# A change to a kernel

A Trainium2 kernel in Tile. Each change is traced through the code before it is run; then its result is given, and at the end why.

## The inputs

From the reference program:

~~~python
D_MODEL = 1024
BATCH = 1
SEQ = 1024
DEPTH = 1
HEAD_DIM = 64
A_HEADS = 8
B_HEADS = 8
IDX_HEADS = 8
IDX_DIM = 64
DILATED_PATTERNS = ((128, 1), (512, 4), (2048, 16))
TOPK_MAX = 256
D_A = A_HEADS * HEAD_DIM
D_B = B_HEADS * HEAD_DIM
D_FF = ((8 * D_MODEL + 767) // 768) * 256
ROPE_THETA = 10000.0
RMS_EPS = 1e-6
BLOCK = 128
ATTN_SCALE = HEAD_DIM ** -0.5
IDX_SCALE = (IDX_DIM ** -0.5) * (IDX_HEADS ** -0.5)
IN_SPLITS = (D_A, D_A, D_A, D_B, HEAD_DIM, HEAD_DIM, IDX_HEADS * IDX_DIM, IDX_DIM, IDX_HEADS, D_MODEL, D_MODEL)
IN_OFFSETS = tuple(int(o) for o in np.cumsum(IN_SPLITS)[:-1])
D_IN = int(sum(IN_SPLITS))
MLA_HEADS = 4
MLA_NOPE = 128
MLA_ROPE = 64
MLA_V = 128
Q_LORA = D_MODEL // 4
KV_LORA = D_MODEL // 8
MLA_QK = MLA_NOPE + MLA_ROPE
MLA_WIDTH = MLA_HEADS * MLA_V
DIFF_HEADS = 4
DIFF_D = 64
DIFF_V = 2 * DIFF_D
DIFF_QK_WIDTH = DIFF_HEADS * 2 * DIFF_D
DIFF_WIDTH = DIFF_HEADS * DIFF_V
MIX_WIDTH = MLA_WIDTH + DIFF_WIDTH
D_FF_2 = 4 * D_MODEL
def setup_inputs(seed=0):
    out = dict(first_inputs(seed))
    for name, value in second_inputs(seed + 1).items():
        if name != "x":
            out[name + "_2"] = value
    return out
def setup_inputs(seed=0):
    import zlib
    import numpy as np
    out = dict(_drawn_inputs(seed))
    spreads = {}
    factors = {'norm_mix': 4.861,
     'norm_ffn': 2.951,
     'attn_norm_w_2': 2.816,
     'q_a_norm_w_2': 8.0,
     'kv_a_norm_w_2': 8.0,
     'mla_q_norm_w_2': 8.0,
     'mla_k_norm_w_2': 8.0,
     'diff_q_norm_w_2': 5.674,
     'diff_k_norm_w_2': 6.226,
     'diff_out_norm_w_2': 41.178,
     'mlp_norm_w_2': 9.195}
    for name, (base, spread) in spreads.items():
        noise = np.random.default_rng([zlib.crc32(name.encode()), seed]).standard_normal(out[name].shape)
        drawn = base * np.exp(spread * noise) if base else spread * noise
        out[name] = __import__('jax').numpy.asarray(drawn.astype(out[name].dtype))
    for name, factor in factors.items():
        out[name] = (out[name] * factor).astype(out[name].dtype)
    return out
~~~

## The kernel

This version passes the check below. Parts that the changes do not touch are left out, as marked.

~~~python
import math
from contextlib import ExitStack
import numpy as np
import concourse.bass as bass
import concourse.tile as tile
from concourse import mybir
from concourse.masks import make_identity
F32 = mybir.dt.float32
F32R = mybir.dt.float32r
BF16 = mybir.dt.bfloat16
I32 = mybir.dt.int32
AF = mybir.ActivationFunctionType
ALU = mybir.AluOpType
AX = mybir.AxisListType
P = 128
T = 1024
NT = T // P
D = 1024
KD = D // P
# ... lines 20 to 22 left out
D_FF = 2816
D_FF2 = 4096
TOPK = 256
IDX_SCALE = (64 ** -0.5) * (8 ** -0.5)
MLA_SCALE = 192 ** -0.5
LAM_INIT = 0.8 - 0.6 * math.exp(0.0)
# ... lines 29 to 35 stand in the diff
    k, n = w.shape
    kc = k // P
    per = max(1, KD // kc)
    nc_ = n // P
    b = w.reshape(kc, P, nc_ // per, per, P).transpose(2, 1, 3, 0, 4)
    return np.ascontiguousarray(b.reshape(nc_ // per, P, per * kc * P))
def _down_tiles(w, groups):
    out = []
    for c0, n in groups:
        out.append(_tiles(w[c0 * P:(c0 + n) * P]))
# ... lines 46 to 52 left out
def _rope_cols(base, heads, width=HD, off=0, group=4):
    cols = []
    for g in range(heads // group):
        for half in range(2):
            for f in range(32):
                for h in range(group):
                    cols.append(base + (g * group + h) * width + off + half * 32 + f)
# ... lines 60 to 71 left out
def _constants():
# ... lines 73 to 82 left out
    mult = ((dist <= 128).astype(int) + ((dist % 4 == 0) & (dist <= 512))
            + ((dist % 16 == 0) & (dist <= 2048)))
    mult = np.where(dist >= 0, mult, 0)
    c["amask"] = np.where(mult > 0, 8.0 * np.log(np.maximum(mult, 1)), NEG).astype(f32)
    c["tri"] = np.where(np.arange(P)[None, :] <= p, 0.0, NEG).astype(f32)
# ... lines 88 to 105 left out
def prepare(inp):
# ... lines 107 to 110 left out
    pair = np.arange(32)
# ... lines 112 to 119 left out
    o["w_va"] = _v_tiles(w[:, 1024:1536])
# ... lines 121 to 135 left out
    rope = _rope_cols(0, 4, width=192, off=128)
# ... lines 137 to 162 left out
class Core:
    def __init__(self, ctx, tc):
        self.tc, self.nc, self.ctx = tc, tc.nc, ctx
        self.const = ctx.enter_context(tc.tile_pool(name="const", bufs=1))
        self.wpool = ctx.enter_context(tc.tile_pool(name="wpool", bufs=3))
        self.small = ctx.enter_context(tc.tile_pool(name="small", bufs=2))
        self.dram = ctx.enter_context(tc.tile_pool(name="dscr", bufs=1, space=bass.MemoryType.DRAM))
        self.psum_ctx = None
        self.banks(g=2, t=2, o=2)
# ... lines 172 to 176 left out
    def load_const(self, src, shape, name, dtype=F32):
# ... lines 178 to 180 left out
    def banks(self, **tags):
        if self.psum_ctx is not None:
            self.psum_ctx.close()
        self.psum_ctx = ExitStack()
        self.ctx.callback(self.psum_ctx.close)
        self.nbufs = tags
        self.psum = self.psum_ctx.enter_context(
            self.tc.tile_pool(name="psum", bufs=1, space=bass.MemoryType.PSUM))
    def g(self):
        return self.psum.tile([P, T], F32, name="g", tag="g", bufs=self.nbufs["g"])
    def bank(self, tag):
        return self.psum.tile([P, 512], F32, name=tag, tag=tag, bufs=self.nbufs[tag])
    def load_w(self, src, n=T):
# ... lines 194 to 201 left out
    def split(self, hi, lo, src, scale=None, eng=None):
        nc = self.nc
        if scale is None:
            nc.scalar.activation(hi, src, AF.Copy)
            (eng or nc.vector).tensor_sub(lo, src, hi.bitcast(F32))
        else:
            nc.scalar.activation(hi, src, AF.Copy, scale=scale)
            nc.vector.scalar_tensor_tensor(lo, src, scale, hi.bitcast(F32),
                                           op0=ALU.mult, op1=ALU.subtract)
    def gemm_steps(self, ps, terms, m=P, halves=(0, 1)):
        nc = self.nc
        last = len(terms) - 1
        for k, (wh, wl, xh, xl) in enumerate(terms):
# ... lines 215 to 223 left out
    def gemm(self, ps, terms, m=P):
        for _ in self.gemm_steps(ps, terms, m):
            pass
    def manual_pe(self):
        return self.tc.manual_schedule(engines={mybir.EngineType.PE})
    def chunk(self, src, xs):
        ps = self.g()
        for _ in self.chunk_steps(ps, src, xs):
            pass
        return ps
    def chunk_steps(self, ps, src, xs):
        hi, lo = self.load_w(src) if isinstance(src, bass.AP) else src
        return self.gemm_steps(ps, [(hi[:, k * P:(k + 1) * P], lo[:, k * P:(k + 1) * P], *xs[k])
                                    for k in range(KD)])
    def v_block(self, src, blk, xs):
        nc = self.nc
        ws = [self.load_w(src[blk * 2 + kh]) for kh in range(2)]
        for half in range(2):
            ps = self.g()
            for i in range(4):
                o = ps[:, i * 256:(i + 1) * 256]
                tk = slice((half * 4 + i) * P, (half * 4 + i + 1) * P)
                for k in range(KD):
                    hi, lo = ws[k // 4]
                    c = slice((k % 4) * 256, (k % 4 + 1) * 256)
                    xh, xl = xs[k]
                    nc.tensor.matmul(o, xh[:, tk], hi[:, c], start=(k == 0), stop=False)
                    nc.tensor.matmul(o, xl[:, tk], hi[:, c], start=False, stop=False)
                    nc.tensor.matmul(o, xh[:, tk], lo[:, c], start=False, stop=(k == KD - 1))
            yield half, ps
    def rsqrt_cols(self, out, src, scale):
        nc = self.nc
        n = src.shape[-1]
        v = self.small.tile([P, n], F32, name="rs_v", tag="rs_v")
        a = self.small.tile([P, n], F32, name="rs_a", tag="rs_a")
        nc.vector.tensor_scalar(v, src, scale, EPS, op0=ALU.mult, op1=ALU.add)
# ... lines 260 to 263 left out
        nc.vector.tensor_scalar(a, a, -0.5, 1.5, op0=ALU.mult, op1=ALU.add)
        nc.vector.tensor_mul(out, out, a)
    def col_sums(self, acc):
        ps = self.bank("t")
# ... lines 268 to 271 left out
    def row_sums(self, terms, m, pool):
        nc = self.nc
        row = pool.tile([4, T], F32, name="row", tag="row", bufs=1)
        for n in range(2):
            s = slice(n * 512, n * 512 + 512)
            ps = self.bank("o")
            for i, (sel, sq, rows) in enumerate(terms):
                nc.tensor.matmul(ps[:m], sel[:rows], sq[:rows, s], start=(i == 0),
                                 stop=(i == len(terms) - 1))
            nc.scalar.activation(row[:m, s], ps[:m], AF.Copy)
        out = self.bank("t")
# ... lines 283 to 286 left out
    def spread(self, cols, m=P, tag="o"):
        for n in range(2):
            ps = self.bank(tag)
            for i in range(4):
                self.nc.tensor.transpose(ps[:m, i * P:(i + 1) * P], cols(4 * n + i), self.ident)
            yield slice(n * 512, n * 512 + 512), ps[:m]
    def norm_rows(self, acc, rbc, scale, name):
        nc = self.nc
        rn = self.small.tile([P, NT], F32, name=name, tag=name, bufs=1)
        self.rsqrt_cols(rn, self.col_sums(acc), scale)
        for s, ps in self.spread(lambda t: rn[:, t:t + 1].to_broadcast([P, P])):
            nc.scalar.activation(rbc[:, s], ps, AF.Copy)
# ... lines 299 to 312 stand in the diff
            hi = pool.tile([P, T], F32R, name="sp_hi", tag=tag)
            lo = pool.tile([P, T], F32R, name="sp_lo", tag=tag)
            self.split(hi[:m], lo[:m], o[:m], scale=scale[i], eng=eng)
            nc.sync.dma_start(scr[i * m:(i + 1) * m, :], hi[:m].bitcast(F32))
            nc.sync.dma_start(scr[(2 + i) * m:(3 + i) * m, :], lo[:m].bitcast(F32))
    def load(self, view, pool, tag, bufs=None, n=T):
        t = pool.tile([P, T], F32R, name=tag, tag=tag, bufs=bufs)
        self.nc.sync.dma_start(t[:, :n].bitcast(F32), view)
        return t
    def load_twice(self, view, pool, tag, bufs=None):
        t = pool.tile([P, T], F32R, name=tag, tag=tag, bufs=bufs)
        self.nc.sync.dma_start(t[:64].bitcast(F32), view)
        self.nc.sync.dma_start(t[64:].bitcast(F32), view)
        return t
    def scores(self, s, w, t, terms):
        nc = self.nc
        for n0 in range(0, w, 512):
            n1 = min(n0 + 512, w)
            for i, (q, k) in enumerate(terms):
                nc.tensor.matmul(s[:, n0:n1], q[:, t * P:(t + 1) * P], k[:, n0:n1],
# ... lines 333 to 344 stand in the diff
        for b in range(2):
            for q in range(2):
                c = b * 256 + q * P
                nc.tensor.transpose(ps[:, c:c + P], tiles[q][:, (kb + b) * P:(kb + b + 1) * P],
                                    self.ident)
        hi = pool.tile([P, 512], F32R, name="pt_hi", tag="pth", bufs=3)
        lo = pool.tile([P, 512], F32R, name="pt_lo", tag="ptl", bufs=3)
        self.split(hi, lo, ps)
        return hi, lo
    def weighted(self, oc, tiles, nkb, vh, vl, pool):
        nc = self.nc
        for g in range(nkb // 2):
            hi, lo = self.transposed(tiles, 2 * g, pool)
            for b in range(2):
                c = slice(b * 256, b * 256 + 256)
                kb = 2 * g + b
                nc.tensor.matmul(oc, vh(kb), hi[:, c], start=(kb == 0), stop=False)
                if vl is not None:
                    nc.tensor.matmul(oc, vl(kb), hi[:, c], start=False, stop=False)
# ... lines 364 to 374 stand in the diff
                    tiles[pos][1]()
                    pos += 1
                last = n == len(job["groups"]) - 1
                waiting.append([group()] + ([job["done"]] if last else []))
                beyond = pos - sum(len(jobs[k]["scores"]) for k in range(i + 1))
                if pos < len(tiles) and beyond < ahead:
# ... lines 381 to 388 stand in the diff
        def scores(j, t):
            def emit():
                if "ops" not in state:
                    state["ops"] = load()
                q, khh, kll, _ = state["ops"]
                w, w2 = P * (t + 1), 256 * (j + 1)
                s = self.g()
                self.scores(s, w2, t, [(q, khh), (q, kll)])
                pr = pool.tile([P, T], F32, name="pr", tag="pr", bufs=8)
                if w < w2:
                    nc.gpsimd.memset(pr[:, w:w2], 0.0)
                self.masked_exp(pr, s, w, mask(t), den()[:, t, row0 // 64:row0 // 64 + 1])
                state[t] = pr
            return emit
        def group(j, g):
            def emit():
                v = state["ops"][3]
                hi, lo = self.transposed([state[2 * j], state[2 * j + 1]], 2 * g, pool)
                def products():
                    if j % 2 == 0 and g == 0:
                        state["o"] = self.bank("o")
# ... lines 410 to 418 left out
        def done(j):
            def emit():
                if j % 2 == 0:
                    return
                cs = slice((j - 1) * 256, (j + 1) * 256)
                o = state["o"]
                half = pool.tile([P, 512], F32, name="half", tag="half", bufs=2)
                hv = half[row0:row0 + 64]
                yv = y()[row0:row0 + 64, cs]
                nc.scalar.activation(hv, o[64:128], AF.Copy)
# ... lines 429 to 435 stand in the diff
                for j in range(NT // 2)]
    def finish_pair(self, y, den, hi, lo, pool):
        nc = self.nc
        di = self.small.tile([P, NT, 2], F32, name="dinv", tag="dinv")
        nc.vector.reciprocal(di, den)
# ... lines 441 to 448 stand in the diff
        ts = sorted(sc)
        n = len(ts)
        mk = lambda name, dt: self.small.tile([P, n], dt, name=name, tag=name, bufs=1)
        u, cand, x, thr, ge = (mk(nm, I32) for nm in ("tk_u", "tk_c", "tk_x", "tk_t", "tk_g"))
        cnt, need = mk("tk_n", F32), mk("tk_m", F32)
        sign = -(1 << 31)
# ... lines 455 to 458 left out
        def count(op):
            for i, t in reversed(list(enumerate(ts))):
# ... lines 461 to 463 left out
                if t >= 5:
                    nc.vector.tensor_scalar(junk[:, :w], sc[t], lim, None, op0=op)
                    nc.scalar.activation(junk[:, :w], junk[:, :w], AF.Copy, accum_out=cnt[:, i:i + 1])
                else:
                    nc.vector.tensor_scalar(junk[:, :w], sc[t], lim, None, op0=op, op1=ALU.add,
                                            accum_out=cnt[:, i:i + 1])
        for b in range(31, -1, -1):
            nc.vector.tensor_scalar(cand, u, (1 << b) if b < 31 else sign, None, op0=ALU.bitwise_or)
            threshold(cand)
            count(ALU.is_ge)
            nc.vector.tensor_scalar(ge, cnt, float(TOPK), None, op0=ALU.is_ge)
            nc.vector.copy_predicated(u, ge, cand)
            yield
        threshold(u)
        count(ALU.is_gt)
        nc.vector.tensor_scalar(need, cnt, -1.0, float(TOPK), op0=ALU.mult, op1=ALU.add)
        for i, t in enumerate(ts):
# ... lines 481 to 484 left out
            nc.vector.tensor_scalar(eq[:, :w], sc[t], lim, None, op0=ALU.is_equal)
            nc.vector.tensor_tensor_scan(run[:, :w], self.one.to_broadcast([P, w]), eq[:, :w], 0.0,
                                         op0=ALU.mult, op1=ALU.add)
            nc.vector.scalar_tensor_tensor(run[:, :w], run[:, :w], need[:, i:i + 1], eq[:, :w],
                                           op0=ALU.is_le, op1=ALU.mult)
            nc.vector.scalar_tensor_tensor(eq[:, :w], sc[t], lim, run[:, :w],
                                           op0=ALU.is_gt, op1=ALU.add)
            nc.vector.tensor_scalar(masks[t], eq[:, :w], -1.0, -NEG, op0=ALU.add, op1=ALU.mult)
            yield
    def add_down(self, src, groups, x_res, act_fn, done=None):
        base = 0
        for gi, (c0, n) in enumerate(groups):
            acts = [act_fn(c0 + i) for i in range(n)]
            per = KD // n
            for q in range(n):
                hi, lo = self.load_w(src[base + q])
                for j in range(per):
# ... lines 502 to 507 left out
                    if done is not None and gi == len(groups) - 1:
                        done(oc)
            base += n
def build(tc, I, out, dump=None, stop=99):
    dump = dump or (lambda name, ap: None)
    nc = tc.nc
    with ExitStack() as top:
        K = Core(top, tc)
        first_w = K.load_w(I["w_in"][0])
        vec = {n: K.load_const(I[n], I[n].shape, n) for n in
               ("norm_mix", "norm_ffn", "norm_final", "attn_norm_w_2", "mlp_norm_w_2",
                "q_a_norm_w_2", "kv_a_norm_w_2", "diff_out_norm_w_2", "gq", "gk", "gkr", "gdq", "gdk",
                "sel4", "hcol", "selk", "sel2", "tri")}
        tri = vec["tri"]
        def dscr(shape, name):
            return K.dram.tile(list(shape), F32, name=name)
        def pool(stack, name, bufs=1, side="left"):
            return stack.enter_context(tc.tile_pool(name=name, bufs=bufs, side=side))
        scr = {n: [dscr([512, T], f"{n}{g}") for g in range(2)] for n in ("qi", "qa", "ka", "qb")}
        scr_kx = dscr([256, T], "kx")
        scr_v = dscr([8, P, NT * P], "va")
        scr_ga = dscr([KD, P, T], "ga")
        scr_gb = dscr([KD, P, T], "gb")
        def head(name, h):
            return scr[name][h // 4].rearrange("(r h) t -> h r t", h=4)[h % 4]
        def kxhead(i):
            return scr_kx.rearrange("(r h) t -> h r t", h=2)[i]
        keep = ExitStack()
        mpool = pool(keep, "mask")
# ... lines 537 to 544 stand in the diff
                x = wk.tile([P, T], F32, name="x", tag="t")
                nc.sync.dma_start(x, I["xT"][k])
                h = up.tile([P, T], F32R, name=f"uh{k}")
                l = up.tile([P, T], F32R, name=f"ul{k}")
                K.split(h, l, x, scale=vec["norm_mix"][:, k:k + 1])
                if k == 0:
# ... lines 551 to 555 left out
                xs.append((h, l))
            win = I["w_in"]
            ps_kx = K.chunk(first_w, xs)
            rbc = up.tile([P, T], F32, name="rbc")
            rn = K.norm_rows(acc, rbc, 1.0 / D, "rn1")
            cr = up.tile([P, T], F32, name="cr")
            sr = up.tile([P, T], F32, name="sr")
            c2 = wk.tile([P, T], F32, name="c2", tag="t")
            s2 = wk.tile([P, T], F32, name="s2", tag="t")
# ... lines 565 to 587 stand in the diff
                    t = t4 * 4 + i
                    nc.tensor.transpose(pt[:, i * 72:(i + 1) * 72], vw[:72, t * P:(t + 1) * P],
                                        K.ident[:72, :72])
                pv = pt[:, :288].rearrange("p (t c) -> p t c", c=72)
                ts4 = slice(t4 * 4, t4 * 4 + 4)
                K.split(vb[:, ts4, :64], vb[:, ts4, 64:], pv[:, :, :64])
# ... lines 594 to 628 stand in the diff
                nc.scalar.activation(gt, ps, AF.Copy)
# ... lines 630 to 639 stand in the diff
            for t in range(FIRST_IDX_TILE):
# ... lines 641 to 675 stand in the diff
            return
        K.banks(g=2, t=3, o=1)
        yab = ExitStack()
        yp = pool(yab, "yab", side="right")
        ya = [(yp.tile([P, T], F32R, name=f"yah{c}"), yp.tile([P, T], F32R, name=f"yal{c}"))
              for c in range(4)]
        yb = [(yp.tile([P, T], F32R, name=f"ybh{c}"), yp.tile([P, T], F32R, name=f"ybl{c}"))
              for c in range(4)]
        with ExitStack() as ph:
            ap = pool(ph, "att1")
            st = pool(ph, "str1", 2)
            pp = pool(ph, "pr1", 4)
            am = ap.tile([P, 1920], F32, name="am")
            nc.sync.dma_start(am, I["amask"])
            shared = {}
            def head_jobs(which, h):
                c, i = h // 2, h % 2
                def load():
                    if which == 0:
                        return (K.load(head("qa", h), st, "q"), K.load_twice(head("ka", h)[:64], st, "khh"),
                                K.load_twice(head("ka", h)[64:], st, "kll"), K.load(scr_v[h], st, "v"))
                    if "k" not in shared:
                        shared["k"] = (K.load_twice(kxhead(0)[:64], st, "khh"),
                                       K.load_twice(kxhead(0)[64:], st, "kll"))
                    return (K.load(head("qb", h), st, "q"), *shared["k"], vb.rearrange("p t d -> p (t d)"))
# ... lines 701 to 706 left out
                den = lambda: lazy("den", lambda: K.small.tile([P, NT, 2], F32, name="den", tag="den"))
                after = (lambda: K.finish_pair(y(), den(), *(ya if which == 0 else yb)[c], pp)) if i else None
                mask = (lambda t: am[:, 896 - P * t:896 + P]) if which == 0 else (lambda t: bmask[t])
                return K.causal_jobs(load, mask, y, 64 * i, den, pp, after)
            with K.manual_pe():
# ... lines 712 to 714 left out
        keep.close()
        if stop <= 2:
            yab.close()
            return
        K.banks(g=2, t=2, o=2)
        mst = ExitStack()
        mp = pool(mst, "merge")
        mg = []
        with ExitStack() as ph:
            wk = pool(ph, "wk2", 2)
            for c2 in range(KD // 2):
                wa = K.load_w(I["w_up_a"][c2])
                wb = K.load_w(I["w_up_b"][c2])
                for j in range(2):
                    c = 2 * c2 + j
                    parts = []
                    for w, ys, sg in ((wa, ya, scr_ga), (wb, yb, scr_gb)):
# ... lines 732 to 735 left out
                        gt = wk.tile([P, T], F32, name="gt", tag="gt", bufs=3)
                        nc.sync.dma_start(gt, sg[c])
                        nc.vector.tensor_mul(gt, ps, gt)
                        parts.append(gt)
# ... lines 740 to 743 left out
                    K.split(h, l, m)
                    mg.append((h, l))
            dump("mg5", mg[5][0].bitcast(F32))
        yab.close()
        x1s = ExitStack()
        xp = pool(x1s, "x1", side="right")
        x1 = [xp.tile([P, T], F32, name=f"x1_{c}") for c in range(KD)]
        us = ExitStack()
        up = pool(us, "u2", side="right")
        def normed_input(ph, c, gcol, acc, wk):
# ... lines 754 to 764 left out
        xs = []
# ... lines 766 to 779 left out
        with ExitStack() as ph:
            hp = pool(ph, "act", 6)
# ... lines 782 to 815 left out
        with ExitStack() as ph:
            up = pool(ph, "u3")
            early = ExitStack()
# ... lines 819 to 823 left out
            xs = []
# ... lines 825 to 890 left out
            win = I["w2_in"]
# ... lines 892 to 980 left out
            for t in range(NT):
# ... lines 982 to 986 left out
                vst = wk.tile([P, 4, 2, P], F32R, name="vst", tag="t")
                K.split(vst[:, :, 0], vst[:, :, 1], ps.rearrange("p (h d) -> p h d", d=P),
                        scale=rkv[:, t:t + 1])
                nc.sync.dma_start(scr_vm.rearrange("h p t c -> p h t c")[:, :, t],
                                  vst.rearrange("p h l d -> p h (l d)").bitcast(F32))
            whq, wlq = K.load_w(I["w2_uq"][0])
            whr, wlr = K.load_w(I["w2_uqr"], 512)
            nc.sync.dma_start(cos, I["cos"])
            nc.sync.dma_start(sin, I["sin"])
            terms = []
            for h in range(4):
# ... lines 998 to 1000 left out
                two_parts(scr_qn[h], ps, scale=vec["gq"][:, 0:1])
                sq = wk.tile([P, T], F32, name="sqn", tag="kn", bufs=4)
                nc.scalar.activation(sq, ps, AF.Square)
                terms.append((vec["hcol"][:, h * 4:(h + 1) * 4], sq, P))
            pr = []
            for z in range(2):
# ... lines 1007 to 1009 left out
                pr.append(ps)
                terms.append((vec["sel4"], squared(ps), P))
            o1, o2 = K.rope(pr[0], pr[1], cos, cos, sin, sin, wk, "t")
            K.spill_parts(scr_qr, o1, o2, wk, "t", scale=(vec["gq"][:, 1:2], vec["gq"][:, 2:3]))
            f = rest_cols("fqr", K.row_sums(terms, 4, wk), rq, 1.0 / 192, width=4)
            nc.vector.tensor_scalar(fq.rearrange("p t h -> p (t h)"), f, MLA_SCALE, None, op0=ALU.mult)
            for i, (dst, gn) in enumerate(((scr_dq, "gdq"), (scr_dk, "gdk"))):
                for h in range(4):
                    ps = K.chunk(win[4 + 4 * i + h], xs)
                    raw = wk.tile([P, T], F32, name="draw", tag="t")
                    nc.scalar.activation(raw, ps, AF.Copy, scale=vec[gn])
# ... lines 1021 to 1027 left out
                    two_parts(dst[h].rearrange("(l p) t -> l p t", l=2), raw)
            for blk in range(2):
                for half, ps in K.v_block(I["w2_dv"], blk, xs):
                    for i in range(4):
                        t = half * 4 + i
                        vst = wk.tile([P, 2, 2, P], F32R, name="vsd", tag="t")
                        K.split(vst[:, :, 0], vst[:, :, 1],
                                ps[:, i * 256:(i + 1) * 256].rearrange("p (h d) -> p h d", d=P),
                                scale=rt[:, t:t + 1])
                        nc.sync.dma_start(
                            scr_vd.rearrange("h p t c -> p h t c")[:, blk * 2:blk * 2 + 2, t],
                            vst.rearrange("p h l d -> p h (l d)").bitcast(F32))
        if stop <= 5:
            cs.close()
            return
        K.banks(g=2, t=3, o=1)
        os_ = ExitStack()
        op = pool(os_, "o2", side="right")
        ot = [op.tile([P, T], F32, name=f"ot{c}") for c in range(8)]
        with ExitStack() as ph:
            st = pool(ph, "str2", 2)
            pp = pool(ph, "pr2", 4)
            for h in range(4):
                qh, ql = (K.load(scr_qn[h][i], st, f"q{i}") for i in range(2))
                kh, kl = (K.load(scr_kn[h][i], st, f"k{i}") for i in range(2))
                qr = K.load(scr_qr.rearrange("(r h) t -> h r t", h=4)[h], st, "q2")
                krv = scr_kr[h // 2].rearrange("(r h) t -> h r t", h=2)[h % 2]
                khh, kll = K.load_twice(krv[:64], st, "k2"), K.load_twice(krv[64:], st, "k3")
                v = st.tile([P, NT, 2, P], F32R, name="v", tag="v")
                nc.sync.dma_start(v.rearrange("p t l d -> p (t l d)").bitcast(F32),
                                  scr_vm[h].rearrange("p t c -> p (t c)"))
                den = K.small.tile([P, NT], F32, name="denm", tag="den")
                for j in range(4):
                    probs = []
                    for t in (2 * j, 2 * j + 1):
                        s = K.g()
                        K.scores(s, T, t, [(qh, kh), (qh, kl), (ql, kh), (qr, khh), (qr, kll)])
                        m = K.small.tile([P, 1], F32, name="mx", tag="mx", bufs=4)
                        nm = K.small.tile([P, 1], F32, name="nmx", tag="nmx", bufs=4)
                        nc.vector.tensor_reduce(m, s, axis=AX.X, op=ALU.max)
                        nc.vector.tensor_scalar(nm, m, fq[:, t, h:h + 1], -1.0, op0=ALU.mult, op1=ALU.mult)
                        pr = pp.tile([P, T], F32, name="pr", tag="pr")
                        nc.scalar.activation(pr, s, AF.Exp, bias=nm, scale=fq[:, t, h:h + 1],
                                             accum_out=den[:, t:t + 1])
                        probs.append(pr)
                    if j % 2 == 0:
                        o = K.bank("o")
                    K.weighted(o[:, (j % 2) * 256:(j % 2) * 256 + 256], probs, NT,
                               lambda kb: v[:, kb, 0], lambda kb: v[:, kb, 1], pp)
                    if j % 2 == 1:
                        di = K.small.tile([P, 4], F32, name="di", tag="di")
                        t0 = 2 * j - 2
                        nc.vector.reciprocal(di, den[:, t0:t0 + 4])
                        bt = K.bank("t")
# ... lines 1082 to 1085 left out
                        nc.scalar.activation(bs, bt, AF.Copy)
                        nc.vector.tensor_mul(ot[h][:, t0 * P:(t0 + 4) * P], o, bs)
            dump("om1", ot[1])
        with ExitStack() as ph:
            st = pool(ph, "str3", 2)
            pp = pool(ph, "pr3", 4)
            for h in range(4):
                qs, khh, kll = [], [], []
                for m in range(2):
                    qs.append(K.load(scr_dq[h].rearrange("(r h) t -> h r t", h=2)[m], st, f"q{m}"))
                    kv = scr_dk[h].rearrange("(r h) t -> h r t", h=2)[m]
                    khh.append(K.load_twice(kv[:64], st, f"kh{m}"))
                    kll.append(K.load_twice(kv[64:], st, f"kl{m}"))
# ... lines 1099 to 1103 left out
                nc.sync.dma_start(gs, bass.AP(tensor=flat.tensor, offset=flat.offset + 127,
# ... lines 1105 to 1107 left out
                den = K.small.tile([P, 2, NT], F32, name="dend", tag="den")
                for j in range(4):
                    probs = []
                    for t in (2 * j, 2 * j + 1):
                        ps = []
                        for m in range(2):
                            s = K.g()
                            K.scores(s, T, t, [(qs[m], khh[m]), (qs[m], kll[m])])
                            pr = pp.tile([P, T], F32, name="pr", tag="pr", bufs=8)
                            K.masked_exp(pr, s, T, gs[:, 896 - P * t:1920 - P * t], den[:, m, t:t + 1])
                            ps.append(pr)
                        cf = K.small.tile([P, 1], F32, name="cf", tag="cf", bufs=4)
                        nc.vector.reciprocal(cf, den[:, 1, t:t + 1])
                        nc.vector.tensor_scalar(cf, cf, den[:, 0, t:t + 1], nlam, op0=ALU.mult, op1=ALU.mult)
                        nc.vector.scalar_tensor_tensor(ps[0], ps[1], cf, ps[0], op0=ALU.mult, op1=ALU.add)
                        probs.append(ps[0])
                    if j % 2 == 0:
                        o = K.bank("o")
                    K.weighted(o[:, (j % 2) * 256:(j % 2) * 256 + 256], probs, NT,
                               lambda kb: v[:, kb, 0], lambda kb: v[:, kb, 1], pp)
                    if j % 2 == 1:
                        s = slice((j - 1) * 256, (j + 1) * 256)
                        nc.scalar.activation(od[:, s], o, AF.Copy)
                        nc.scalar.activation(osq[:, s], o, AF.Square)
                di = K.small.tile([P, NT], F32, name="di", tag="did")
                dv = K.small.tile([P, NT], F32, name="dv", tag="dvd")
                nc.vector.reciprocal(di, den[:, 0])
                nc.vector.tensor_mul(dv, K.row_sums([(K.one, osq, P)], 1, pp), di)
                nc.vector.tensor_mul(dv, dv, di)
                fo = K.small.tile([P, NT], F32, name="fo", tag="fo")
                K.rsqrt_cols(fo, dv, 1.0 / 128)
                nc.vector.tensor_mul(fo, fo, di)
                nc.vector.tensor_scalar(fo, fo, 1.0 - LAM_INIT, None, op0=ALU.mult)
                for s, bc in K.spread(lambda t: fo[:, t:t + 1].to_broadcast([P, P]), tag="t"):
                    nc.vector.scalar_tensor_tensor(ot[4 + h][:, s], od[:, s], vec["diff_out_norm_w_2"],
# ... lines 1143 to 1148 left out
        K.banks(g=2, t=2, o=2)
        x1s, us = ExitStack(), ExitStack()
        xs = []
        with ExitStack() as ph:
            hp = pool(ph, "oparts")
# ... lines 1154 to 1162 left out
            up = pool(us, "u4", side="right")
# ... lines 1164 to 1173 left out
        with ExitStack() as ph:
            hp = pool(ph, "act2", 6)
# ... lines 1176 to 1210 left out
~~~

## The check

Each version is built for the chip and then run in the instruction-level simulator with its race detector on. The run must end, and the outputs must be finite and agree with the reference within bounds. A version can fail by a data race, a semaphore race, a deadlock, NaN or inf, wrong values, a read of memory that it has not written, or a refusal by the build. The simulator fills memory that was never written with NaN and refuses most reads of bytes that still belong to an earlier tile. Tile gives a tile its slot at its first write; tiles of one tag take their slots in the order in which the code first writes them, while other ready work may be reordered; a deadlock over slots is found when the kernel is built.

## Change 1, to the kernel above

~~~diff
--- before.py
+++ after.py
@@ -29,7 +29,7 @@
 FF_GROUPS = [(g * 4, min(4, D_FF // P - g * 4)) for g in range((D_FF // P + 3) // 4)]
 FF2_GROUPS = [(g * 4, 4) for g in range(D_FF2 // P // 4)]
 FIRST_IDX_TILE = 2
-LAG = 300
+SKIP = 48
 def _tiles(w, cols=None):
     if cols is not None:
         w = w[:, cols]
@@ -299,14 +299,13 @@
         return rn
     def rope(self, a, b, ca, cb, sa, sb, pool, tag, m=P):
         nc = self.nc
-        t = [pool.tile([P, T], F32, name=f"rope{i}", tag=tag) for i in range(4)]
-        nc.vector.tensor_mul(t[0][:m], a, ca)
-        nc.vector.tensor_mul(t[1][:m], b, sb)
-        nc.vector.tensor_mul(t[2][:m], b, cb)
-        nc.vector.tensor_mul(t[3][:m], a, sa)
-        nc.gpsimd.tensor_sub(t[0][:m], t[0][:m], t[1][:m])
-        nc.gpsimd.tensor_add(t[2][:m], t[2][:m], t[3][:m])
-        return t[0], t[2]
+        t = []
+        for i, (x, f) in enumerate(((a, ca), (a, sa), (b, sb), (b, cb))):
+            t.append(pool.tile([P, T], F32, name=f"rope{i}", tag=tag))
+            nc.vector.tensor_mul(t[i][:m], x, f)
+        nc.gpsimd.tensor_sub(t[0][:m], t[0][:m], t[2][:m])
+        nc.gpsimd.tensor_add(t[1][:m], t[1][:m], t[3][:m])
+        return t[0], t[1]
     def spill_parts(self, scr, o1, o2, pool, tag, m=P, scale=(None, None), eng=None):
         nc = self.nc
         for i, o in enumerate((o1, o2)):
@@ -333,12 +332,10 @@
                                  start=(i == 0), stop=(i == len(terms) - 1))
     def masked_exp(self, pr, s, w, mask, den):
         nc = self.nc
-        m = self.small.tile([P, 1], F32, name="mx", tag="mx", bufs=4)
         nm = self.small.tile([P, 1], F32, name="nmx", tag="nmx", bufs=4)
-        nc.vector.tensor_tensor_reduce(out=pr[:, :w], in0=s[:, :w], in1=mask, scale=0.125,
-                                       scalar=-3e38, op0=ALU.add, op1=ALU.max, accum_out=m)
-        nc.vector.tensor_scalar(nm, m, -1.0, None, op0=ALU.mult)
-        nc.scalar.activation(pr[:, :w], pr[:, :w], AF.Exp, bias=nm, accum_out=den)
+        nc.vector.tensor_tensor_reduce(out=pr[:, :w], in0=s[:, :w], in1=mask, scale=-0.125,
+                                       scalar=3e38, op0=ALU.add, op1=ALU.min, accum_out=nm)
+        nc.scalar.activation(pr[:, :w], pr[:, :w], AF.Exp, bias=nm, scale=-1.0, accum_out=den)
     def transposed(self, tiles, kb, pool):
         nc = self.nc
         ps = self.bank("t")
@@ -364,11 +361,22 @@
                 nc.tensor.matmul(oc, vh(kb), lo[:, c], start=False, stop=(kb == nkb - 1))
     def pipeline(self, jobs, ahead=6, lag=2, fill=lambda: None):
         tiles = [(i, f) for i, job in enumerate(jobs) for f in job["scores"]]
-        pos, waiting = 0, []
+        pos, waiting, later, count = 0, [], [], 0
+        def advance(gen):
+            delay = next(gen, None)
+            if delay is not None:
+                later.append((count + delay, gen))
         def flush(keep):
             while len(waiting) > keep:
                 for f in waiting.pop(0):
-                    f()
+                    gen = f()
+                    if gen is not None:
+                        advance(gen)
+        def due(everything=False):
+            for item in list(later):
+                if everything or item[0] <= count:
+                    later.remove(item)
+                    advance(item[1])
         for i, job in enumerate(jobs):
             for n, group in enumerate(job["groups"]):
                 while pos < len(tiles) and tiles[pos][0] <= i:
@@ -381,8 +389,12 @@
                     tiles[pos][1]()
                     pos += 1
                 flush(lag)
+                count += 1
+                due()
                 fill()
         flush(0)
+        while later:
+            due(True)
     def causal_jobs(self, load, mask, y, row0, den, pool, after=None):
         nc = self.nc
         state = {}
@@ -429,7 +441,7 @@
                 nc.scalar.activation(yv, o[:64], AF.Copy)
                 nc.gpsimd.tensor_add(yv, yv, hv)
                 if j == NT // 2 - 1 and after is not None:
-                    after()
+                    return after()
             return emit
         return [{"scores": [scores(j, 2 * j), scores(j, 2 * j + 1)],
                  "groups": [group(j, g) for g in range(j + 1)], "done": done(j)}
@@ -441,8 +453,10 @@
         ex = pool.tile([P, NT, 2, 64], F32, name="dexp", tag="yn", bufs=2)
         nc.gpsimd.tensor_copy(ex, di.unsqueeze(3).to_broadcast([P, NT, 2, 64]))
         yn = pool.tile([P, T], F32, name="yn", tag="yn", bufs=2)
+        yield 5
         for s, ps in self.spread(lambda t: ex[:, t].rearrange("p a b -> p (a b)"), tag="t"):
             nc.vector.tensor_mul(yn[:, s], y[:, s], ps)
+            yield 2
         self.split(hi, lo, yn, eng=nc.gpsimd)
     def topk_steps(self, sc, tri, masks, pool):
         nc = self.nc
@@ -537,8 +551,9 @@
         bmask = [mpool.tile([P, P * (t + 1)], BF16, name=f"bm{t}") for t in range(NT)]
         vb = mpool.tile([P, NT, P], F32R, name="vb")
         with ExitStack() as ph:
+            ep = pool(ph, "idx1")
             up = pool(ph, "u1")
-            wk = pool(ph, "wk1", 5)
+            wk = pool(ph, "wk1", 4)
             xs = []
             acc = wk.tile([P, T], F32, name="acc", tag="t")
             for k in range(KD):
@@ -565,23 +580,27 @@
             for t, n in ((c2, "cos2"), (s2, "sin2"), (cr, "cos"), (sr, "sin")):
                 nc.sync.dma_start(t, I[n])
                 nc.vector.tensor_mul(t, t, rbc)
+            def pair_steps(c, sname, g):
+                a, b = K.g(), K.g()
+                yield from K.chunk_steps(a, win[c], xs)
+                yield from K.chunk_steps(b, win[c + 1], xs)
+                o1, o2 = K.rope(a, b, cr, cr, sr, sr, wk, "r")
+                K.spill_parts(scr[sname][g], o1, o2, wk, "t", eng=None if sname == "qi" else nc.gpsimd)
             def pair(c, sname, g):
-                a = K.chunk(win[c], xs)
-                b = K.chunk(win[c + 1], xs)
-                o1, o2 = K.rope(a, b, cr, cr, sr, sr, wk, "t")
-                K.spill_parts(scr[sname][g], o1, o2, wk, "t", eng=None if sname == "qi" else nc.gpsimd)
+                for _ in pair_steps(c, sname, g):
+                    pass
             ps = ps_kx
             o1, o2 = K.rope(ps[:64], ps[64:], c2[:64], c2[64:], s2[:64], s2[64:], wk, "t", m=64)
             K.spill_parts(scr_kx, o1, o2, wk, "t", m=64)
-            kihh = K.load_twice(kxhead(1)[:64], up, "kihh")
-            kill = K.load_twice(kxhead(1)[64:], up, "kill")
+            kihh = K.load_twice(kxhead(1)[:64], ep, "kihh")
+            kill = K.load_twice(kxhead(1)[64:], ep, "kill")
             hi, lo = K.load_w(I["w_vw"], KD * 72)
             ps = K.g()
             K.gemm(ps, [(hi[:, k * 72:(k + 1) * 72], lo[:, k * 72:(k + 1) * 72], *xs[k])
                         for k in range(KD)], m=72)
             vw = wk.tile([P, T], F32, name="vw", tag="t")
             nc.vector.tensor_mul(vw[:72], ps[:72], rbc[:72])
-            wi = up.tile([P, NT, 8], F32, name="wi")
+            wi = ep.tile([P, NT, 8], F32, name="wi")
             for t4 in range(2):
                 pt = K.bank("t")
                 for i in range(4):
@@ -594,35 +613,43 @@
                 nc.vector.tensor_scalar(wi[:, ts4], pv[:, :, 64:], IDX_SCALE, None, op0=ALU.mult)
             dump("vb", vb.bitcast(F32))
             dump("wi", wi)
-            for g in range(2):
-                pair(1 + 2 * g, "qi", g)
-            sc = {t: up.tile([P, P * (t + 1)], F32, name=f"sc{t}") for t in range(FIRST_IDX_TILE, NT)}
-            def idx_head(h):
-                q = K.load(head("qi", h), wk, "qis", bufs=2)
-                for t in sorted(sc):
-                    for n0 in range(0, P * (t + 1), 512):
-                        w = min(512, P * (t + 1) - n0)
-                        s = K.bank("o")
-                        for i, k in enumerate((kihh, kill)):
-                            nc.tensor.matmul(s[:, :max(w, 256)], q[:, t * P:(t + 1) * P],
-                                             k[:, n0:n0 + max(w, 256)], start=(i == 0), stop=(i == 1))
-                        r = wk.tile([P, 512], F32, name="relu", tag="relu", bufs=2)
-                        nc.scalar.activation(r[:, :w], s[:, :w], AF.Relu)
-                        d = sc[t][:, n0:n0 + w]
-                        if h == 0:
-                            nc.vector.tensor_scalar(d, r[:, :w], wi[:, t, h:h + 1], None, op0=ALU.mult)
-                        else:
-                            nc.vector.scalar_tensor_tensor(d, r[:, :w], wi[:, t, h:h + 1], d,
-                                                           op0=ALU.mult, op1=ALU.add)
+            sc = {t: ep.tile([P, P * (t + 1)], F32, name=f"sc{t}") for t in range(FIRST_IDX_TILE, NT)}
+            def idx_pieces(heads):
+                count = 0
+                for h in heads:
+                    q = K.load(head("qi", h), wk, "qis", bufs=2)
+                    for t in sorted(sc):
+                        for n0 in range(0, P * (t + 1), 512):
+                            w = min(512, P * (t + 1) - n0)
+                            s = K.bank("ot"[count % 2])
+                            count += 1
+                            for i, k in enumerate((kihh, kill)):
+                                nc.tensor.matmul(s[:, :max(w, 256)], q[:, t * P:(t + 1) * P],
+                                                 k[:, n0:n0 + max(w, 256)], start=(i == 0), stop=(i == 1))
+                            r = wk.tile([P, 512], F32, name="relu", tag="relu", bufs=2)
+                            nc.scalar.activation(r[:, :w], s[:, :w], AF.Relu)
+                            d = sc[t][:, n0:n0 + w]
+                            if h == 0:
+                                nc.vector.tensor_scalar(d, r[:, :w], wi[:, t, h:h + 1], None, op0=ALU.mult)
+                            else:
+                                nc.vector.scalar_tensor_tensor(d, r[:, :w], wi[:, t, h:h + 1], d,
+                                                               op0=ALU.mult, op1=ALU.add)
+                            yield
+            def weave(steps, pieces, every, skip=0):
+                for i, _ in enumerate(steps):
+                    if i >= skip and i % every == 0:
+                        next(pieces, None)
             def value_half(blk, half, ps):
-                vst = wk.tile([P, 4, 4, P], F32R, name="vst", tag="vst", bufs=1)
+                vst = [wk.tile([P, 2, 4, P], F32R, name="vst", tag="qis", bufs=2) for _ in range(2)]
                 for i in range(4):
                     t = half * 4 + i
                     src = ps[:, i * 256:(i + 1) * 256].rearrange("p (h d) -> p h d", d=64)
-                    K.split(vst[:, :, i, :64], vst[:, :, i, 64:], src, scale=rn[:, t:t + 1])
+                    for z in range(2):
+                        K.split(vst[z][:, :, i, :64], vst[z][:, :, i, 64:], src[:, 2 * z:2 * z + 2],
+                                scale=rn[:, t:t + 1])
                 for h in range(4):
                     nc.sync.dma_start(scr_v[blk * 4 + h][:, half * 512:(half + 1) * 512],
-                                      vst[:, h].rearrange("p t d -> p (t d)").bitcast(F32))
+                                      vst[h // 2][:, h % 2].rearrange("p t d -> p (t d)").bitcast(F32))
             def gate(c, dst):
                 ps = K.chunk(win[c], xs)
                 gt = wk.tile([P, T], F32, name="gt", tag="t")
@@ -630,10 +657,18 @@
                 nc.gpsimd.tensor_mul(gt, gt, rbc)
                 nc.scalar.activation(gt, gt, AF.Sigmoid)
                 nc.sync.dma_start(dst, gt)
-            for h in range(8):
-                idx_head(h)
-            for g in range(2):
-                pair(5 + 2 * g, "qa", g)
+            with K.manual_pe():
+                pair(1, "qi", 0)
+                pieces = idx_pieces(range(4))
+                weave(pair_steps(3, "qi", 1), pieces, 3, SKIP)
+                weave(pair_steps(5, "qa", 0), pieces, 3)
+                for _ in pieces:
+                    pass
+                pieces = idx_pieces(range(4, 8))
+                weave(pair_steps(7, "qa", 1), pieces, 3)
+                weave(pair_steps(9, "ka", 0), pieces, 3)
+                for _ in pieces:
+                    pass
             for t in sc:
                 nc.vector.tensor_add(sc[t][:, t * P:], sc[t][:, t * P:], tri)
             dump("sc7", sc[7])
@@ -641,35 +676,19 @@
                 if t:
                     nc.gpsimd.memset(bmask[t][:, :t * P], 0.0)
                 nc.vector.tensor_copy(bmask[t][:, t * P:], tri)
-            steps = K.topk_steps(sc, tri, bmask, wk)
-            def step(n=1):
-                for _ in range(n):
-                    next(steps, None)
-            hp = lambda: tc.high_priority(offset=LAG)
+            steps = K.topk_steps(sc, tri, bmask, ep)
+            pair(11, "ka", 1)
+            for blk in range(2):
+                for half, ps in K.v_block(I["w_va"], blk, xs):
+                    value_half(blk, half, ps)
             for g in range(2):
-                with hp():
-                    pair(9 + 2 * g, "ka", g)
-                step(2)
-            for blk in range(2):
-                it = K.v_block(I["w_va"], blk, xs)
-                for _ in range(2):
-                    with hp():
-                        half, ps = next(it)
-                        value_half(blk, half, ps)
-                    step()
+                pair(13 + 2 * g, "qb", g)
             for c in range(KD):
-                with hp():
-                    gate(17 + c, scr_ga[c])
-                step()
+                gate(17 + c, scr_ga[c])
             for c in range(KD):
-                with hp():
-                    gate(25 + c, scr_gb[c])
-                step()
-            for g in range(2):
-                with hp():
-                    pair(13 + 2 * g, "qb", g)
-                step(3)
-            step(20)
+                gate(25 + c, scr_gb[c])
+            for _ in steps:
+                pass
             dump("bm7", bmask[7])
         if stop <= 1:
             keep.close()
~~~

### Trace

1. The hunks, in order.
 - `LAG` becomes `SKIP = 48`.
 - `rope` makes its four tiles one at a time and reorders the products to a·ca, a·sa, b·sb, b·cb. It returns `t[0], t[1]`.
 - `masked_exp` takes a negated minimum straight into `nm` and drops tile `mx`.
 - `pipeline` gains `later`, `advance` and `due`; `done` returns `after()`, and `finish_pair` becomes a generator.
 - Phase 1 gains pool `ep` ("idx1"), and `wk1` goes from 5 to 4 bufs.
 - `pair` becomes `pair_steps` with rope tag "r"; the kx rope keeps tag "t".
 - `kihh`, `kill`, `wi` and `sc` move to `ep`. The indexer becomes `idx_pieces`, alternating banks "o" and "t", woven into projections under `manual_pe`.
 - `vst` becomes two tiles on tag "qis".
 - The later phase-1 work is flat, with the top-k steps drained at the end from `ep`.

2. `SKIP`: its only printed use is `weave(pair_steps(3, "qi", 1), pieces, 3, SKIP)`. The removed `LAG` was used by `hp`, which is also removed. Nothing printed still names it.

3. `rope` arithmetic. The old result is t0 = a·ca − b·sb and t2 = b·cb + a·sa. The new one has t[0]=a·ca, t[1]=a·sa, t[2]=b·sb, t[3]=b·cb, giving t[0]−t[2] and t[1]+t[3]. Both values are the same, and the return `t[0], t[1]` matches. The gpsimd operands are SBUF tiles, so the Trainium skill's ban on GpSimd touching PSUM is respected; the products that read PSUM stay on the vector engine.

4. `rope` slots, with the number of live tiles counted. The products are written in order 0, 1, 2, 3, and the first gpsimd combination needs t[0] and t[2]; the second needs t[1] and t[3]. So t[0] and t[1] are both live when t[2] is first written, and no combination can free either before that. Question: does every caller have slots for that?
 - `pair_steps` uses tag "r" in `wk`, whose default is 4. Four tiles fit, with nothing else printed on "r". For the next pair, t[2] and t[3] are freed by the gpsimd operations, and t[0], t[1] by the splits in `spill_parts`. This closes.
 - The kx call is `K.rope(ps[:64], ps[64:], c2[:64], c2[64:], s2[:64], s2[64:], wk, "t", m=64)`. It stays on "t" and needs its own count in step 5.

5. Tag "t" of `wk` at the kx rope. `c2 = wk.tile([P, T], F32, name="c2", tag="t")` and the same for `s2` carry no `bufs`, so they use the pool's default, now 4. `acc` and the `x` tiles are earlier tiles on that tag and can be released after their last uses (`acc` in `norm_rows`). In the best case they hold nothing.
 - c2 is first written by `nc.sync.dma_start(t, I[n])`: slot 1. s2: slot 2.
 - t[0] = a·c2[:64]: slot 3.
 - t[1] = a·s2[:64]: slot 4.
 - t[2] = b·s2[64:]: a fifth tile; all four slots are taken.

6. Which of the four could be released before t[2] is written?
 - c2 is read last by the product `(b, cb)`, which writes t[3], after t[2].
 - s2 is read last by `(b, sb)`, which is the very instruction that writes t[2].
 - t[0] is read by `tensor_sub(t[0], t[0], t[2])`, which needs t[2], and then by the spill.
 - t[1] is read by `tensor_add(t[1], t[1], t[3])`, which needs t[3].
 Every release depends on t[2] or on something after it. A slot is a whole tile, so the half-partition use (`m=64`) frees nothing. First writes within a tag keep code order, so t[3] cannot go ahead of t[2] to free c2; it would need a slot itself anyway.

7. The old code as a cross-check of the count. With 5 slots: c2, s2, t0 (a·ca), t1 (b·sb) and t2 (b·cb) fill five. c2's last read is t2's product, so c2's slot is then free for t3 (a·sa). `tensor_sub` on t0 and t1 also frees t1. Five suffices there. In the new order five would just hold t[2], after which s2 is free for t[3]. With four, t[2] has no slot. The cycle is closed by the printed lines alone.

8. `masked_exp`: the value is −0.125·(s+mask), with its minimum into `nm`, equal to −max. Then exp(−1·pr + nm) = exp(0.125(s+mask) − max). The accumulator seed 3e38 suits a minimum. Masked entries become large positive, then exp of a large negative. The values hold.

9. `pipeline`: `group()` returns the callable `products`, whose tail is left out. `emit` in `done` returns the generator only at j = 3 with `after`. `advance` runs it to `yield 5`, then twice to `yield 2`, then to the split; `while later: due(True)` drains the rest. `ex` and `yn` have 2 slots each, and one pair finishes long before the one after next. This looks settled, apart from the hidden lines.

10. Phase-1 weave. `idx_pieces(range(4))` reads `scr["qi"][0]`, written by `pair(1, "qi", 0)` beforehand. Heads 4 to 7 start after `pair_steps(3, "qi", 1)` has been exhausted. PSUM has g=2 of two banks each plus t=2 and o=2, eight banks in all; a and b hold both "g" tiles while pieces use only "o" and "t". The two `vst` tiles are 2·4·128·4 = 4096 bytes, equal to a "qis" tile, and two slots hold both. The top-k scratch tags are left out, so their counts in `ep` cannot be checked.

11. Weighing. The kx rope is on the only path through phase 1 and its slot cycle does not depend on scheduling: t[2] waits for a release that can only follow t[2]. The other hunks show no earlier fault. The forecast is that slot allocation reaches a standstill at the third product of the kx rope, found when the kernel is built.

Verdict before the run: it deadlocks (chance of passing: 4 in 100).

### Result

The version deadlocked.

~~~text
DeadlockException: Deadlock detected!
Tile g_425 (needed by I-433, InstMatmult from kernel.py::218) is waiting for a slot of tag 'g' (without tag= or offset=, a tile's tag is its name) of pool 'psum' (bufs=2); all of that tag's slots are held by g_222, g_349.
Tile w_raw_791 (needed by I-792, InstDMACopy from kernel.py::196) is waiting for a slot of tag 'wr' of pool 'wpool' (bufs=2); all of that tag's slots are held by w_raw_559, w_raw_613.
Tile w_hi_561 (needed by I-563, InstActivation from kernel.py::199) is waiting for a slot of tag 'wh' of pool 'wpool' (bufs=2); all of that tag's slots are held by w_hi_429, w_hi_483.
Tile rope2_319 (needed by I-320, InstTensorTensor from kernel.py::305) is waiting for a slot of tag 't' of pool 'wk1' (bufs=4); all of that tag's slots are held by c2_305, rope0_315, rope1_317, s2_306.
If the tiles on a line above must be live at the same time, raise bufs= for their tag or give some of them another tag.
  line 1225, in kernel: with tile.TileContext(nc) as tc:
~~~

## Trying a fix

Steps 5 and 6 found it: `rope2_319` needs a fifth slot of tag 't' in 'wk1' (bufs=4), held by `c2_305`, `s2_306`, `rope0_315` and `rope1_317`. The kx products need slots apart from the tables; the existing four-slot tag "r" supplies them without new space.

~~~diff
--- before.py
+++ after.py
@@ -591,5 +591,5 @@
                     pass
             ps = ps_kx
-            o1, o2 = K.rope(ps[:64], ps[64:], c2[:64], c2[64:], s2[:64], s2[64:], wk, "t", m=64)
+            o1, o2 = K.rope(ps[:64], ps[64:], c2[:64], c2[64:], s2[:64], s2[64:], wk, "r", m=64)
             K.spill_parts(scr_kx, o1, o2, wk, "t", m=64)
             kihh = K.load_twice(kxhead(1)[:64], ep, "kihh")
~~~

Tag "t" then holds only `c2` and `s2` during the products, and "r" holds the four products. The spill finds two free slots of "t" at once, and its splits release "r" for the first `pair`. The slot total is unchanged. What remains open is the printed later `rope` call on tag "t" in a pool whose count is left out, and the top-k scratch tags now in `ep`. Either could hide a second standstill, but a pass is likelier. Chance of passing: 84 in 100.

The patched version passed the check.

The run confirms that with the four kx products on "r" the whole version builds and passes, so neither of the forecast's two open risks stops it; it was not run on a chip. The patch cures the fault and keeps every part of the change. It gives up separate slots for the kx rope and the first `pair`, whose products may wait for them. The products' order in `rope` was another place to mend.

## Why change 1 failed

Tiles of one tag are first written in code order, a rule from the check's text, so each first write needs a slot that is free, or one whose release does not depend on that write or a later one. Before the change the tag had five slots, and a·ca and b·sb came first, so `tensor_sub` could free `t[1]` without waiting for the two later products.

On a chip. The build stops while the instructions are being ordered, so no program exists and nothing reaches a chip.

The trace in hindsight. The forecast was right, and steps 5 and 6 decided it. One statement in step 9 is false: `ex` and `yn` do not have 2 slots each. Both are made from the same pool with `tag="yn", bufs=2`, so they share two slots and one pair takes both; the forecast did not rest on it. Steps 9 and 10 lean partly on left-out lines (the rest of `products`, the top-k scratch tags). The failing build stopped before it could settle them; the patched version passed with those hunks in place, so no second fault showed there.

To carry over. When a change adds tiles to a tag, reorders their first writes or last uses, or lowers that tag's slots, recount for every caller, counting other tiles on the tag such as the factors, and check that at each first write some slot is free or can be released without waiting for that write or a later one.
